# Routing hand-off from the Vector engine to the Tensor engine ahead of the expert loop in the delta-net, pool and MoE block

A Trainium2 kernel in raw Bass, reviewed for correctness before it was run.

## The reference

~~~python
import math, functools
import jax, jax.numpy as jnp
from jax import lax
import numpy as np
D_MODEL = 1024
BATCH = 1
SEQ = 256
DEPTH = 1
CHUNK = 64
DN_HEADS = 8
DN_HEAD_DIM = 64
DN_WIDTH = DN_HEADS * DN_HEAD_DIM
CONV_WIDTH = 4
POOL_GROUPS = 4
POOL_WINDOWS = (2, 4, 8, 16)
POOL_WIDTH = D_MODEL // 2
POOL_GROUP_DIM = POOL_WIDTH // POOL_GROUPS
N_BRANCH = 2
IN_WIDTH = 3 * DN_WIDTH + DN_WIDTH + 2 * DN_HEADS + POOL_WIDTH + N_BRANCH * D_MODEL
N_EXPERTS = 32
TOP_K = 4
D_FF = D_MODEL
SWIGLU_LIMIT = 7.0
SWIGLU_ALPHA = 1.702
NORM_EPS = 1e-6
kernel_name = "hybrid_deltanet_pool_moe_block"
def rms_norm(x, g):
    xf = x.astype(jnp.float32)
    y = xf * lax.rsqrt(jnp.mean(xf * xf, axis=-1, keepdims=True) + NORM_EPS)
    return (y * g.astype(jnp.float32)).astype(x.dtype)
def l2_normalize(t):
    return t * lax.rsqrt(jnp.sum(t * t, axis=-1, keepdims=True) + NORM_EPS)
def causal_depthwise_conv(u, w):
    K = w.shape[0]
    L = u.shape[1]
    up = jnp.pad(u, ((0, 0), (K - 1, 0), (0, 0)))
    return sum(up[:, j:j + L] * w[j] for j in range(K))
def chunked_gated_delta_rule(q, k, v, beta, g):
    B, H, L, dk = q.shape
    dv = v.shape[-1]
    n = L // CHUNK
    rs = lambda t: t.reshape(B, H, n, CHUNK, *t.shape[3:])
    q, k, v, beta, g = rs(q), rs(k), rs(v), rs(beta), rs(g)
    G = jnp.cumsum(g, axis=-1)
    causal = jnp.tril(jnp.ones((CHUNK, CHUNK), dtype=bool))
    strict = jnp.tril(jnp.ones((CHUNK, CHUNK), dtype=bool), -1)
    decay = jnp.exp(jnp.where(causal, G[..., :, None] - G[..., None, :], -jnp.inf))
    kk = jnp.einsum('bhncd,bhned->bhnce', k, k)
    A = jnp.where(strict, beta[..., :, None] * kk * decay, 0.0)
    eye = jnp.eye(CHUNK, dtype=jnp.float32)
    T = lax.linalg.triangular_solve(eye + A, jnp.broadcast_to(eye, A.shape),
                                    left_side=True, lower=True)
    eG = jnp.exp(G)
    W = jnp.einsum('bhnce,bhned->bhncd', T, k * (beta * eG)[..., None])
    U = jnp.einsum('bhnce,bhned->bhncd', T, v * beta[..., None])
    qk = jnp.einsum('bhncd,bhned->bhnce', q, k) * decay
    qg = q * eG[..., None]
    kd = k * jnp.exp(G[..., -1:] - G)[..., None]
    glast = jnp.exp(G[..., -1])
    def step(S, inp):
        Wc, Uc, qkc, qgc, kdc, gc = inp
        v_new = Uc - jnp.einsum('bhcd,bhdv->bhcv', Wc, S)
        o = jnp.einsum('bhcd,bhdv->bhcv', qgc, S) + jnp.einsum('bhce,bhev->bhcv', qkc, v_new)
        S = S * gc[..., None, None] + jnp.einsum('bhcd,bhcv->bhdv', kdc, v_new)
        return S, o
    xs = tuple(jnp.moveaxis(t, 2, 0) for t in (W, U, qk, qg, kd, glast))
    S0 = jnp.zeros((B, H, dk, dv), jnp.float32)
    _, o = lax.scan(step, S0, xs)
    return jnp.moveaxis(o, 0, 2).reshape(B, H, L, dv)
def trailing_mean(u, w):
    L = u.shape[1]
    cs = jnp.cumsum(u.astype(jnp.float32), axis=1)
    cs = jnp.pad(cs, ((0, 0), (w, 0), (0, 0)))
    window_sum = cs[:, w:] - cs[:, :L]
    count = jnp.minimum(jnp.arange(L) + 1, w).astype(jnp.float32)
    return (window_sum / count[None, :, None]).astype(u.dtype)
def multiscale_pool(u, pool_w, pool_scale):
    B, L, _ = u.shape
    ug = u.reshape(B, L, POOL_GROUPS, POOL_GROUP_DIM)
    pooled = jnp.stack([trailing_mean(ug[:, :, i], POOL_WINDOWS[i]) for i in range(POOL_GROUPS)],
                       axis=2) - ug
    y = jnp.einsum('blgc,gcd->blgd', pooled, pool_w)
    return y.reshape(B, L, POOL_WIDTH) * pool_scale
def moe_ffn(h, w_router, b_router, w_gate_up, b_gate_up, w_down, b_down):
    B, L, D = h.shape
    t = h.reshape(B * L, D)
    logits = (t @ w_router + b_router).astype(jnp.float32)
    top_v, top_i = lax.top_k(logits, TOP_K)
    top_w = jax.nn.softmax(top_v, axis=-1)
    comb = jnp.sum(jax.nn.one_hot(top_i, N_EXPERTS, dtype=jnp.float32) * top_w[..., None],
                   axis=1).astype(h.dtype)
    y = jnp.zeros_like(t)
    for e in range(N_EXPERTS):
        gu = t @ w_gate_up[e] + b_gate_up[e]
        gate, up = gu[:, :D_FF], gu[:, D_FF:]
        gate = jnp.minimum(gate, SWIGLU_LIMIT)
        up = jnp.clip(up, -SWIGLU_LIMIT, SWIGLU_LIMIT)
        act = gate * jax.nn.sigmoid(SWIGLU_ALPHA * gate) * (up + 1.0)
        y = y + comb[:, e:e + 1] * (act @ w_down[e] + b_down[e])
    return y.reshape(B, L, D)
def setup_inputs(seed: int = 0) -> dict:
    key = jax.random.key(seed)
    ks = jax.random.split(key, 24)
    f32 = jnp.float32
    nrm = lambda k, shape, s: jax.random.normal(k, shape, f32) * s
    dt = jnp.exp(jax.random.uniform(ks[4], (DEPTH, DN_HEADS), f32,
                                    math.log(1e-3), math.log(1e-1)))
    return {
        "x": jax.random.normal(ks[0], (BATCH, SEQ, D_MODEL), f32),
        "g_mix": 1.0 + nrm(ks[1], (DEPTH, D_MODEL), 0.02),
        "w_in": nrm(ks[2], (DEPTH, D_MODEL, IN_WIDTH), D_MODEL ** -0.5),
        "conv_w": nrm(ks[3], (DEPTH, CONV_WIDTH, 3 * DN_WIDTH), CONV_WIDTH ** -0.5),
        "a_log": jnp.log(jax.random.uniform(ks[5], (DEPTH, DN_HEADS), f32, 1.0, 16.0)),
        "dt_bias": dt + jnp.log(-jnp.expm1(-dt)),
        "dn_norm": 1.0 + nrm(ks[6], (DEPTH, DN_HEAD_DIM), 0.02),
        "w_up_a": nrm(ks[7], (DEPTH, DN_WIDTH, D_MODEL), DN_WIDTH ** -0.5),
        "pool_w": nrm(ks[8], (DEPTH, POOL_GROUPS, POOL_GROUP_DIM, POOL_GROUP_DIM), POOL_GROUP_DIM ** -0.5),
        "pool_scale": 1.0 + nrm(ks[9], (DEPTH, POOL_WIDTH), 0.02),
        "w_up_b": nrm(ks[10], (DEPTH, POOL_WIDTH, D_MODEL), POOL_WIDTH ** -0.5),
        "w_out": nrm(ks[11], (DEPTH, D_MODEL, D_MODEL), D_MODEL ** -0.5),
        "g_ffn": 1.0 + nrm(ks[12], (DEPTH, D_MODEL), 0.02),
        "w_router": nrm(ks[13], (DEPTH, D_MODEL, N_EXPERTS), D_MODEL ** -0.5),
        "b_router": nrm(ks[14], (DEPTH, N_EXPERTS), 0.01),
        "w_gate_up": nrm(ks[15], (DEPTH, N_EXPERTS, D_MODEL, 2 * D_FF), D_MODEL ** -0.5),
        "b_gate_up": nrm(ks[16], (DEPTH, N_EXPERTS, 2 * D_FF), 0.01),
        "w_down": nrm(ks[17], (DEPTH, N_EXPERTS, D_FF, D_MODEL), D_FF ** -0.5),
        "b_down": nrm(ks[18], (DEPTH, N_EXPERTS, D_MODEL), 0.01),
        "g_final": 1.0 + nrm(ks[19], (D_MODEL,), 0.02),
    }
def reference(x, g_mix, w_in, conv_w, a_log, dt_bias, dn_norm, w_up_a, pool_w, pool_scale,
              w_up_b, w_out, g_ffn, w_router, b_router, w_gate_up, b_gate_up, w_down, b_down,
              g_final):
    f32 = jnp.float32
    B, L, D = x.shape
    sizes = [3 * DN_WIDTH, DN_WIDTH, DN_HEADS, DN_HEADS, POOL_WIDTH]
    split_idx = [int(s) for s in np.cumsum(sizes)]
    for l in range(DEPTH):
        h = rms_norm(x, g_mix[l])
        p = h @ w_in[l]
        qkv, z, b_raw, a_raw, u, gates = jnp.split(p, split_idx, axis=-1)
        qkv = jax.nn.silu(causal_depthwise_conv(qkv, conv_w[l]))
        q, k, v = jnp.split(qkv, 3, axis=-1)
        heads = lambda t: t.reshape(B, L, DN_HEADS, DN_HEAD_DIM).transpose(0, 2, 1, 3).astype(f32)
        q = l2_normalize(heads(q)) * (DN_HEAD_DIM ** -0.5)
        k = l2_normalize(heads(k))
        v = heads(v)
        beta = jax.nn.sigmoid(b_raw.astype(f32)).transpose(0, 2, 1)
        g = (-jnp.exp(a_log[l].astype(f32))
             * jax.nn.softplus(a_raw.astype(f32) + dt_bias[l].astype(f32))).transpose(0, 2, 1)
        o = chunked_gated_delta_rule(q, k, v, beta, g).transpose(0, 2, 1, 3)
        o = rms_norm(o, dn_norm[l]) * jax.nn.silu(z.reshape(B, L, DN_HEADS, DN_HEAD_DIM).astype(f32))
        y_a = o.reshape(B, L, DN_WIDTH).astype(x.dtype) @ w_up_a[l]
        y_b = multiscale_pool(u, pool_w[l], pool_scale[l]) @ w_up_b[l]
        gate_a, gate_b = jnp.split(jax.nn.sigmoid(gates), N_BRANCH, axis=-1)
        x = x + (gate_a * y_a + gate_b * y_b) @ w_out[l]
        x = x + moe_ffn(rms_norm(x, g_ffn[l]), w_router[l], b_router[l], w_gate_up[l],
                        b_gate_up[l], w_down[l], b_down[l])
    return rms_norm(x, g_final)
_drawn_inputs = setup_inputs
def setup_inputs(seed=0):
    import zlib
    import numpy as np
    out = dict(_drawn_inputs(seed))
    spreads = {}
    factors = {'dn_norm': 2.827,
     'b_gate_up': 8.0,
     'b_down': 24.017,
     'g_final': 23.0,
     'pool_scale': 3.717,
     'b_router': 3.071}
    for name, (base, spread) in spreads.items():
        noise = np.random.default_rng([zlib.crc32(name.encode()), seed]).standard_normal(out[name].shape)
        drawn = base * np.exp(spread * noise) if base else spread * noise
        out[name] = __import__('jax').numpy.asarray(drawn.astype(out[name].dtype))
    for name, factor in factors.items():
        out[name] = (out[name] * factor).astype(out[name].dtype)
    return out
~~~

## The kernel before

This version deadlocked:

~~~text
DeadlockException: Deadlock detected!
simulate(): machine quiescent with 15 timeline(s) still parked — deadlock:
  core 0 I-1986: parked on DeviceAcquire { device: Engine { engine: PE, component: WAIT_STAGE }, role: OTHER, parts: DeviceParts { mask: 65535, mode: 0 } }
  core 0 I-1986: parked on SemWait { wait: SyncWait { sync_type: semaphore, id: 167, ant_name: Some("route_ready"), wait_mode: sem_ge_imm, wait_value: Some(1), wait_reg: None }, receive_overhead_ns: 29 }
  core 0 I-1987: parked on DeviceAcquire { device: Engine { engine: PE, component: WAIT_STAGE }, role: OTHER, parts: DeviceParts { mask: 65535, mode: 0 } }
  core 0 I-1989: parked on DeviceAcquire { device: Engine { engine: PE, component: WAIT_STAGE }, role: OTHER, parts: DeviceParts { mask: 65535, mode: 0 } }
  core 0 I-2689: parked on SemWait { wait: SyncWait { sync_type: semaphore, id: 168, ant_name: Some("combT_done"), wait_mode: sem_ge_imm, wait_value: Some(1), wait_reg: None }, receive_overhead_ns: 7 }
  core 0 I-2690: parked on DeviceAcquire { device: Engine { engine: DVE, component: WAIT_STAGE }, role: OTHER, parts: DeviceParts { mask: 65535, mode: 0 } }
  core 0 I-2691: parked on DeviceAcquire { device: Engine { engine: DVE, component: WAIT_STAGE }, role: OTHER, parts: DeviceParts { mask: 65535, mode: 0 } }
  core 0 I-2692: parked on DeviceAcquire { device: Engine { engine: DVE, component: WAIT_STAGE }, role: OTHER, parts: DeviceParts { mask: 65535, mode: 0 } }
[cut]
~~~

Parts that the change does not touch are left out, as marked.

~~~python
from contextlib import ExitStack
import concourse.bass as bass
import numpy as np
from concourse import mybir
F32 = mybir.dt.float32
I32 = mybir.dt.int32
ALU = mybir.AluOpType
ACT = mybir.ActivationFunctionType
AX = mybir.AxisListType
P = 128
D = 1024
L = 256
TT = L // P
KD = D // P
HEADS, HD = 8, 64
HP = HEADS // 2
C = 64
NCH = L // C
SLOTS = HP * NCH
HALF = SLOTS // 2
DN = HEADS * HD
TAPS = 4
POOLS = (2, 4, 8, 16)
UPAD = 16
E = 32
TOP_K = 4
F = D
LIMIT, ALPHA = 7.0, 1.702
EPS = 1e-6
CAP = 64
ROUNDS = L // CAP
UNIT = 2 * D
GU_UNITS = KD
WD_UNITS = F // P // 2
LEVELS = (2, 4, 8, 16, 32)
# ... lines 36 to 41 left out
NCONST = _at
# ... lines 43 to 47 left out
NPARAM = _at
MARK, GONE = -3.2e38, -3.3e38
# ... lines 50 to 76 left out
GROUPS = ([("k", K0), ("k", K0 + 256), ("q", Q0), ("q", Q0 + 256), ("v", V0), ("v", V0 + 256),
           ("u", U0), ("u", U0 + 256), ("z", Z0), ("z", Z0 + 256)]
          + [("gb", GB0 + 256 * i) for i in range(4)] + [("ga", GA0 + 256 * i) for i in range(4)])
W_SLOTS = 2
WUSE = ([("in", g) for g in range(14)] + [("pool", 0), ("pool", 1)] + [("ub", i) for i in range(4)]
        + [("in", g) for g in range(14, 18)] + [("ua", i) for i in range(4)]
        + [("wo", i) for i in range(4)])
W_ON_DVE = ("ub", "ua", "wo")
# ... lines 85 to 88 left out
JOBS = ([(n, h) for n in ("KT", "VT", "KK", "KQ", "AT") for h in (0, 1)]
# ... lines 90 to 96 left out
JOB = {j: n for n, j in enumerate(JOBS)}
# ... lines 98 to 135 left out
ORDER = schedule()
# ... lines 137 to 140 left out
def build_program(nc, x, consts, params, w_in, pool_w, w_up_a, w_up_b, w_out, w_router,
                  w_gate_up, b_gate_up, w_down, b_down, g_final, out):
    with ExitStack() as ctx:
        def sb(name, shape, dt=F32):
            return ctx.enter_context(nc.sbuf_tensor(name, shape, dt))
        def sem(name):
            return ctx.enter_context(nc.semaphore(name))
        ps = ctx.enter_context(nc.psum_tensor("ps", [P, 8, 512], F32))
# ... lines 149 to 166 left out
        CP = 4 + L
# ... lines 168 to 176 left out
        LT = [slots(o), slots(0)]
        AT, N = slots(SLOTS * C), slots(2 * SLOTS * C)
        T = gates[:, 0, 0:4].rearrange("p b n -> p (b n)").rearrange("p (s n) -> p s n", s=SLOTS)
        ktok = gates[:, 0, 4:8].rearrange("p b n -> p (b n)").rearrange("p (s n) -> p s n", s=SLOTS)
        WT, U = A, AT
# ... lines 182 to 201 left out
        NPOS = ROUNDS * E + 1
# ... lines 203 to 250 left out
        x2T_done, h2T_ready, logits_done = sem("x2T_done"), sem("h2T_ready"), sem("logits_done")
        soft_in, soft_exp, mask_ready, count_done, route_ready = (
            sem("soft_in"), sem("soft_exp"), sem("mask_ready"), sem("count_done"), sem("route_ready"))
        combT_done, combT_ready, zero_ready = sem("combT_done"), sem("combT_ready"), sem("zero_ready")
        flag_ready = sem("flag_ready")
        dve_step = sem("dve_step")
        act_step = sem("act_step")
# ... lines 258 to 287 left out
        def _(sp):
# ... lines 289 to 343 left out
            with sp.Fori(1, E) as i:
                load_expert(i, i)
            sp.wait_ge(flag_ready, 1)
            over = sp.value_load(flag[0:1, 0:1], min_val=0, max_val=L)
            with sp.If(over > CAP):
# ... lines 349 to 357 left out
        def _(pe):
# ... lines 359 to 370 left out
                                   wring[:, g % W_SLOTS, k, b * P:(b + 1) * P], hT[:, k, :],
                                   start=k == 0, stop=k == KD - 1)
                if b == 1:
                    mm.then_inc(w_done, 1)
            def job(name, h):
                j = JOB[(name, h)]
                if j >= 3:
                    after_job(pe, JOBS[j - 3])
                banks = bank_q((name, h))
                level = name.lstrip("MTN")
                if name in ("WS", "O", "DS"):
                    n = h
                    if name == "WS":
                        pe.wait_ge(s_ready, n)
                    if name == "DS" or name == "O":
                        if n == 0:
                            after_job(pe, ("U", 0))
                            after_job(pe, ("U", 1))
                        else:
                            after_job(pe, ("WS", n))
                    if name == "O" and n == 0:
                        pe.wait_ge(qg_ready, 1)
                    vn = chunk(U, 0) if n == 0 else vnew
                    for hp in range(HP):
                        for q in range(2):
                            r = slice(q * C, (q + 1) * C)
                            o_ = banks[q][:, hp * C:(hp + 1) * C]
                            if name == "WS":
                                mm = pe.matmul(o_, chunk(WT, n)[r, hp], S[r, hp], start=True, stop=True)
                            elif name == "DS":
                                mm = pe.matmul(o_, chunk(kd, n)[r, hp], vn[r, hp], start=True, stop=True)
                            else:
                                if n:
                                    pe.matmul(o_, S[r, hp], chunk(egr, n)[r, hp], start=True, stop=False)
                                mm = pe.matmul(o_, vn[r, hp], chunk(qkT, n)[r, hp], start=n == 0, stop=True)
                    mm.then_inc(dn_pe, 1)
                    return
                if (name, h) == ("KT", 0):
                    pe.wait_ge(normed, HP)
                    pe.wait_ge(rows_diff, 1)
                    pe.wait_ge(rows_exp, 1)
                    pe.wait_ge(norm_sqrt, 2)
                if name == "VT":
                    pe.wait_ge(silu_ready, 6)
                if (name, h) == ("VT", 0):
                    pe.wait_ge(cols_ready, 1)
                if name == "KQ":
                    pe.wait_ge(normed, 2 * HP)
                if name == "AT":
                    after_job(pe, ("KK", h))
                if name[0] == "M":
                    pe.wait_ge(base_ready, 2 * (h + 1))
                    pe.wait_ge(lt_ready, 2 * LEVELS.index(int(level)) + h + 1)
                    if level != "2":
                        after_job(pe, (f"TN{int(level) // 2}", h))
                if name[0:2] in ("TN", "NT"):
                    after_job(pe, (f"M{level}", h))
                    if level != "2":
                        after_job(pe, (f"NT{int(level) // 2}", h))
                if name in ("WT", "U"):
                    after_job(pe, ("NT32", h))
                    pe.wait_ge(tok_scaled, 2 * (h + 1) if name == "WT" else 4 + h + 1)
                for s in range(HALF):
                    sl = h * HALF + s
                    hp, n = sl // NCH, sl % NCH
                    tok = slice(n * C, (n + 1) * C)
                    for q in range(2):
                        r = slice(q * C, (q + 1) * C)
                        lt = LT[LEVELS.index(int(level)) % 2] if name[0] == "M" else None
                        a, b = {
                            "KT": lambda: (kT[r, hp, tok], eye[r]), "VT": lambda: (vT[r, hp, tok], eye[r]),
                            "KK": lambda: (kT[r, hp, tok], kT[r, hp, tok]),
                            "KQ": lambda: (kT[r, hp, tok], qT[r, hp, tok]),
                            "AT": lambda: (A[r, sl], eye[r]), "M": lambda: (lt[r, sl], T[r, sl]),
                            "TN": lambda: (TTm[r, sl], N[r, sl]), "NT": lambda: (N[r, sl], TTm[r, sl]),
                            "WT": lambda: (Kb[r, sl], TTm[r, sl]), "U": lambda: (TTm[r, sl], vtok[r, sl]),
                        }[name.rstrip("0123456789")]()
                        mm = pe.matmul(banks[q][:, s * C:(s + 1) * C], a, b, start=True, stop=True)
                mm.then_inc(dn_pe, 1)
            pe.wait_ge(tables_landed, 32)
            for t in range(TT):
                pe.wait_ge(xn_ready, t + 1)
                for k in range(KD):
                    mm = pe.transpose(ps[:, 2 + 2 * t + k // 4, (k % 4) * P:(k % 4 + 1) * P],
                                      xn[:, t, k * P:(k + 1) * P], ident)
                    if k % 4 == 3:
                        mm.then_inc(xT_done, 1)
            pe.wait_ge(hT_ready, 4)
            def group(g):
                project(g, 0)
                project(g, 1)
            def sums_of_squares(i):
                pe.wait_ge(sq_ready, i + 1)
                if i:
                    pe.wait_ge(norm_sqrt, 1)
                for hp in range(HP):
                    mm = pe.matmul(ps[:, 2 + hp // 2, (hp % 2) * L:(hp % 2 + 1) * L], ones_blk,
                                   sq[:, hp], start=True, stop=True)
                mm.then_inc(sumsq_done, 1)
            group(0)
            pe.wait_ge(small_landed, 48)
            for t in range(TT):
                for k in range(KD):
                    mm = pe.matmul(ps[:, 6, t * 16:t * 16 + 16], hT[:, k, t * P:(t + 1) * P], w_ba[:, k],
                                   start=k == 0, stop=k == KD - 1)
            mm.then_inc(ba_done, 1)
            group(1)
            group(2)
            pe.wait_ge(g_ready, 1)
            pe.wait_ge(decay_act, 1)
            for t in range(TT):
                for r in range(2):
                    n = 2 * t + r
                    for q in range(2):
                        for i, (m, v) in enumerate(((tri, gtok), (ident, beta_t), (ones_blk, gtok))):
                            o_ = ps[q * C:(q + 1) * C, 6, 64 + 16 * i:80 + 16 * i].rearrange(
                                "p (hp n) -> p hp n", hp=HP)[:, :, n]
                            mm = pe.matmul(o_, m[:, r * C:(r + 1) * C],
                                           v[:, t].rearrange("p (hp q) -> p hp q", q=2)[:, :, q],
                                           start=True, stop=True)
            mm.then_inc(cols_done, 1)
            group(3)
            sums_of_squares(0)
            group(4)
            pe.wait_ge(g_ready, 2)
            for hp in range(HP):
                for t in range(TT):
                    for q in range(2):
                        mm = pe.matmul(ps[q * C:(q + 1) * C, 4 + hp // 2,
                                          (hp % 2) * L + t * P:(hp % 2) * L + (t + 1) * P],
                                       ones[:, 0:C], gtri[:, t, 2 * hp + q], start=True, stop=True)
            mm.then_inc(rows_done, 1)
            group(5)
            sums_of_squares(1)
            def up_project(kind, i, w, v):
                bank = bank_free(kind, i)
                for b in range(2):
                    m = 2 * i + b
                    for k in range(4):
                        mm = pe.matmul(ps[:, bank, b * L:(b + 1) * L], w[:, k, m * P:(m + 1) * P],
                                       v[:, k], start=k == 0, stop=k == 3)
                mm.then_inc(w_done, 1)
            for what, *which in ORDER:
                if what == "job":
                    job(*which)
                elif what == "in":
                    project(*which)
                elif what == "pool":
                    i = which[0]
                    bank = bank_free("pool", i)
                    pe.wait_ge(pooled_ready, 4)
                    for g in (2 * i, 2 * i + 1):
                        mm = pe.matmul(ps[:, bank, (g % 2) * L:(g % 2 + 1) * L], poolw[:, g],
                                       ub[:, 0, g, UPAD:], start=True, stop=True)
                    mm.then_inc(w_done, 1)
                elif what == "ub":
                    if which[0] == 0:
                        pe.wait_ge(upb_landed, 16)
                        pe.wait_ge(w_act, wuse("pool", 1)[1])
                    up_project("ub", which[0], upb, ub[:, 1, :, UPAD:])
                elif what == "osum":
                    pe.wait_ge(o_sq, 1)
                    for hp in range(HP):
                        mm = pe.matmul(ps[:, 2 + hp // 2, (hp % 2) * L:(hp % 2 + 1) * L], ones_blk,
                                       sq[:, hp], start=True, stop=True)
                    mm.then_inc(o_sumsq, 1)
            pe.wait_ge(upa_landed, 16)
            pe.wait_ge(o_ready, HP)
            for i in range(4):
                up_project("ua", i, upa, zT)
            pe.wait_ge(wout_landed, 32)
            for i in range(4):
                t, c = i // 2, i % 2
                bank = bank_free("wo", i)
                for k in range(KD):
                    pe.wait_ge(mix_ready, k // 2 + 1)
                    mm = pe.matmul(ps[:, bank, :], gates[:, 0, k, t * P:(t + 1) * P],
                                   wout[:, k, c * 512:(c + 1) * 512], start=k == 0, stop=k == KD - 1)
                mm.then_inc(w_done, 1)
            for t in range(TT):
                pe.wait_ge(xn2_ready, t + 1)
                for k in range(KD):
                    mm = pe.transpose(ps[:, 2 + 2 * t + k // 4, (k % 4) * P:(k % 4 + 1) * P],
                                      xn2[:, t, k * P:(k + 1) * P], ident)
                    if k % 4 == 3:
                        mm.then_inc(x2T_done, 1)
            for t in range(TT):
                pe.wait_ge(h2T_ready, 2 * t + 2)
                for k in range(KD):
                    mm = pe.matmul(ps[:, 6, t * E:(t + 1) * E], h2T[:, k, t * P:(t + 1) * P], wrt[:, k],
                                   start=k == 0, stop=k == KD - 1)
                mm.then_inc(logits_done, 1)
            mask = rt[:, 64:64 + TT * E].rearrange("p (t e) -> p t e", t=TT)
            pe.wait_ge(mask_ready, 1)
            pe.matmul(ps[:, 7, 0:E], cc("before"), mask[:, 0], start=True, stop=True)
            pe.matmul(ps[:, 7, E:2 * E], ones, mask[:, 0], start=True, stop=False)
            pe.matmul(ps[:, 7, E:2 * E], cc("before"), mask[:, 1], start=False, stop=True)
            pe.matmul(ps[0:1, 7, 64:64 + E], ones[:, 0:1], mask[:, 0], start=True, stop=False)
            pe.matmul(ps[0:1, 7, 64:64 + E], ones[:, 0:1], mask[:, 1], start=False, stop=True).then_inc(
                count_done, 1)
            pe.wait_ge(route_ready, 1)
            for t in range(TT):
                mm = pe.transpose(ps[0:E, 6, 128 + t * P:128 + (t + 1) * P], comb[:, t, 0:E], ident)
            mm.then_inc(combT_done, 1)
            pe.wait_ge(combT_ready, 1)
            pe.wait_ge(late_landed, 32)
            def y(t, c):
                return ps[:, 4 + 2 * t + c, :]
            for t in range(TT):
                for c in range(2):
                    pe.matmul(y(t, c), combT[:, t * P:(t + 1) * P], b_dn[:, c * 512:(c + 1) * 512],
                              start=True, stop=False, skip_group_check=True)
            pe.wait_ge(zero_ready, 3)
            def gather(i):
                pe.wait_ge(sel_ready, i + 1)
                for k in range(KD):
                    for t in range(TT):
                        mm = pe.matmul(ps[:, 3, k * CAP:(k + 1) * CAP], xn2[:, t, k * P:(k + 1) * P],
                                       sel[:, t, :], start=t == 0, stop=t == TT - 1)
                mm.then_inc(gathered, 1)
            def scatter():
                for t in range(TT):
                    for c in range(2):
                        r = slice(c * CAP, (c + 1) * CAP)
                        mm = pe.matmul(y(t, c), ctS[r, t * P:(t + 1) * P], outS[r, :],
                                       start=False, stop=False, skip_group_check=True)
                mm.then_inc(scattered, 1)
            def expert(i):
                pe.wait_ge(xe_ready, i + 1)
                pe.wait_ge(gu_read, i)
                pe.wait_ge(bias_landed, 16 * (i + 1))
                for a in range(4):
                    r = slice((a % 2) * CAP, (a % 2 + 1) * CAP)
                    mm = pe.matmul(ps[r, a // 2, :], ones[0:1, 0:CAP], b_gu[:, a * 512:(a + 1) * 512],
                                   start=True, stop=False)
                mm.then_inc(bias_used, 1)
                for k in range(GU_UNITS):
                    pe.wait_ge(gu_landed[k], 16 * (i + 1))
                    for a in range(4):
                        r = slice((a % 2) * CAP, (a % 2 + 1) * CAP)
                        mm = pe.matmul(ps[r, a // 2, :], xe[:, k, :], ring[:, k, a * 512:(a + 1) * 512],
                                       start=False, stop=k == GU_UNITS - 1)
                    mm.then_inc(gu_used, 1)
                pe.wait_ge(selw_ready, i + 1)
                pe.wait_ge(actT_copied, i)
                for t in range(TT):
                    mm = pe.transpose(ps[:, 2, t * P:(t + 1) * P], selw[:, t, :], ident)
                mm.then_inc(ct_done, 1)
                pe.wait_ge(out_copied, i)
                scatter()
                gather(i + 1)
                pe.wait_ge(ct_copied, i + 1)
                pe.wait_ge(act_ready, i + 1)
                for j in range(4):
                    mm = pe.transpose(ps[:, 2, j * P:(j + 1) * P], act_a[:, j * P:(j + 1) * P], ident)
                mm.then_inc(actT_done, 1)
                pe.wait_ge(actT_copied, i + 1)
                pe.wait_ge(xe_ready, i + 2)
                for k in range(KD):
                    if k % 2 == 0:
                        pe.wait_ge(wd_landed[k // 2], 16 * (i + 1))
                    half, j = k // 4, k % 4
                    lhs = actT[:, j * P + half * CAP:j * P + (half + 1) * CAP]
                    for c in range(2):
                        w = ring[:, GU_UNITS + k // 2, (k % 2) * D + c * 512:(k % 2) * D + (c + 1) * 512]
                        mm = pe.matmul(ps[c * CAP:(c + 1) * CAP, 3, :], lhs, w, start=k == 0, stop=k == KD - 1)
                    if k % 2 == 1:
                        mm.then_inc(wd_used, 1)
            gather(0)
            with pe.Fori(0, E) as i:
                expert(i)
            pe.wait_ge(flag_ready, 1)
            over = pe.value_load(flag[0:1, 0:1], min_val=0, max_val=L)
            with pe.If(over > CAP):
                with pe.Fori(E, ROUNDS * E) as i:
                    expert(i)
                pe.wait_ge(out_copied, ROUNDS * E)
            pe.wait_ge(out_copied, E)
            scatter()
        @block.vector
        def _(dve):
            steps = [0]
            def step(ins):
                steps[0] += 1
                ins.then_inc(dve_step, 1)
                dve.wait_ge(dve_step, steps[0])
            def add_scaled(o_, a, s, b, o0=ALU.mult, o1=ALU.add):
                return dve.scalar_tensor_tensor(out=o_, in0=a, scalar=s, in1=b, op0=o0, op1=o1)
            dve.memset(eps_c, EPS).then_inc(zero_ready, 1)
            junk = zT.rearrange("p b n -> p (b n)")
            for t in range(TT):
                dve.wait_ge(x_landed[t], 16)
                step(dve.tensor_tensor_reduce(out=junk, in0=xs[:, t], in1=xs[:, t], scale=1.0, scalar=0.0,
                                              op0=ALU.mult, op1=ALU.add, accum_out=ssx[:, t:t + 1]))
            dve.tensor_scalar(ssx, ssx, 1.0 / D, EPS, ALU.mult, ALU.add).then_inc(ss_ready, 1)
            dve.wait_ge(var_sqrt, 1)
            step(dve.reciprocal(rstd, rstd))
            for t in range(TT):
                dve.tensor_scalar(xn[:, t], xs[:, t], rstd[:, t:t + 1], None, ALU.mult).then_inc(xn_ready, 1)
            dve.wait_ge(tables_landed, 32)
            for t in range(TT):
                for h in range(2):
                    dve.wait_ge(xT_done, 2 * t + h + 1)
                    dve.tensor_tensor(
                        hT[:, 4 * h:4 * h + 4, t * P:(t + 1) * P],
                        ps[:, 2 + 2 * t + h, :].rearrange("p (k n) -> p k n", k=4),
                        bc(pp("gmix")[:, 4 * h:4 * h + 4], P), ALU.mult).then_inc(hT_ready, 1)
            conv = pp("conv").rearrange("p (b j) -> p b j", b=12)
            def convolve(g):
                dve.wait_ge(w_act, g + 1)
                if g == 0:
                    dve.wait_ge(pads_zeroed, 1)
                for b in (2 * g, 2 * g + 1):
                    step(dve.tensor_scalar(cq[:, b], cpad[:, b, 1:1 + L], conv[:, b, 0:1], None, ALU.mult))
                    for j in range(1, TAPS):
                        ins = add_scaled(cq[:, b], cpad[:, b, 1 + j:1 + j + L], conv[:, b, j:j + 1], cq[:, b])
                        if j < TAPS - 1:
                            step(ins)
                    ins.then_inc(conv_ready, 1)
            def silu(g):
                dve.wait_ge(sig_ready, g + 1)
                dve.tensor_tensor(cq[:, 2 * g:2 * g + 2], cq[:, 2 * g:2 * g + 2], sg, ALU.mult).then_inc(
                    silu_ready, 1)
            def normalise(i):
                dve.wait_ge(norm_sqrt, i + 1)
                step(dve.reciprocal(sq, sq))
                for hp in range(HP):
                    v = (kT, qT)[i][:, hp]
                    add_scaled(v, v, (1.0, HD ** -0.5)[i], sq[:, hp], ALU.mult, ALU.mult).then_inc(normed, 1)
            convolve(0)
            dve.wait_ge(ba_done, 1)
            bav = ps[:, 6, 0:32].rearrange("p (t n) -> p t n", t=TT)
            step(dve.tensor_tensor(av, bav[:, :, HEADS:], rep(pp("dtb"), TT), ALU.add))
            add_scaled(ab, av, -1.0, av, ALU.mult, ALU.max).then_inc(ba_read, 1)
            convolve(1)
            silu(0)
            silu(1)
            dve.wait_ge(sp_exp, 1)
            step(add_scaled(sp_, av, 0.0, ab, ALU.max, ALU.add))
            add_scaled(gtok, sp_, -1.0, rep(ea, TT), ALU.mult, ALU.mult).then_inc(g_ready, 1)
            dve.wait_ge(g_ready, 1)
            for t in range(TT):
                ins = dve.tensor_tensor(gtri[:, t], rep(tri, HEADS), bc(gtok[:, t], P), ALU.mult)
            ins.then_inc(g_ready, 1)
            convolve(2)
            dve.wait_ge(cols_done, 1)
            dve.tensor_copy(sm[:, 112:160], ps[:, 6, 64:112]).then_inc(cols_ready, 1)
            dve.wait_ge(cols_ready, 1)
            dve.tensor_tensor(kdf, colL, colG, ALU.subtract).then_inc(cols_ready, 1)
            silu(2)
            convolve(3)
            silu(3)
            dve.wait_ge(cols_exp, 1)
            dve.tensor_tensor(bEG, colB, eG, ALU.mult).then_inc(cols_all, 1)
            normalise(0)
            convolve(4)
            dve.wait_ge(rows_done, 1)
            diff = Kb
            step(dve.tensor_tensor(diff, flat_banks(4, C),
                                   bc(colG, C), ALU.subtract))
            dve.tensor_scalar(F2, diff, 0.0, None, ALU.min).then_inc(rows_diff, 1)
            dve.tensor_scalar(F1, diff, 0.0, None, ALU.max).then_inc(rows_diff, 1)
            silu(4)
            convolve(5)
            silu(5)
            normalise(1)
            dve.wait_ge(rows_exp, 1)
            dve.wait_ge(normed, 2 * HP)
            dve.tensor_tensor(egr, egr, qT.rearrange("p b (n c) -> p (b n) c", c=C), ALU.mult).then_inc(qg_ready, 1)
            dest = {"KT": ktok, "VT": vtok, "AT": AT, "TN": T, "NT": TTm, "WT": WT, "U": U}
            def empty(name, h):
                banks = bank_q((name, h))
                kind = name.rstrip("0123456789")
                dve.wait_ge(dn_pe, JOB[(name, h)] + 1)
                if kind == "WT" and h == 0:
                    dve.wait_ge(lt_ready, 2 * len(LEVELS))
                if kind in dest:
                    ins = dve.tensor_copy(dest[kind][0:C, h * HALF:(h + 1) * HALF],
                                          banks[0].rearrange("p (s n) -> p s n", n=C))
                elif kind == "O":
                    ins = dve.tensor_copy(oT[0:C, :, h * C:(h + 1) * C],
                                          banks[0][:, 0:HP * C].rearrange("p (s n) -> p s n", n=C))
                elif kind in ("WS", "DS"):
                    for q in range(2):
                        r = slice(q * C, (q + 1) * C)
                        v = banks[q][:, 0:HP * C].rearrange("p (s n) -> p s n", n=C)
                        if kind == "WS":
                            ins = dve.tensor_tensor(vnew[r], chunk(U, h)[r], v, ALU.subtract)
                        elif h == 0:
                            ins = dve.tensor_copy(S[r], v)
                        else:
                            ins = dve.tensor_tensor(S[r], Sg[r], v, ALU.add)
                    if kind == "DS":
                        ins.then_inc(s_ready, 1)
                        dve.wait_ge(s_ready, h + 1)
                        ins = dve.tensor_tensor(Sg, S, bc(egl.rearrange("p (hp n) -> p hp n", hp=HP)[
                            :, :, h + 1], C), ALU.mult)
                else:
                    for q in range(2):
                        r = slice(q * C, (q + 1) * C)
                        sl = slice(h * HALF, (h + 1) * HALF)
# ... lines 772 to 868 left out
            step(dve.tensor_reduce(rt[0:1, 490:491], ps[0:1, 7, 64:64 + E], AX.X, ALU.max))
            dve.tensor_copy(flag[0:1, 0:1], rt[0:1, 490:491]).then_inc(flag_ready, 1)
            def build_sel(i):
                for t in range(TT):
# ... lines 873 to 884 left out
            def expert(i):
# ... lines 886 to 898 left out
                empty_gather(i + 1)
            dve.wait_ge(flag_ready, 1)
            dve.wait_ge(combT_done, 1)
            build_sel(0)
# ... lines 903 to 924 left out
        def _(act):
# ... lines 926 to 1050 left out
            with act.Fori(0, E) as i:
                expert(i)
            act.wait_ge(flag_ready, 1)
            over = act.value_load(flag[0:1, 0:1], min_val=0, max_val=L)
            with act.If(over > CAP):
# ... lines 1056 to 1113 left out
INPUTS = ("x", "consts", "params", "w_in", "pool_w", "w_up_a", "w_up_b", "w_out", "w_router",
          "w_gate_up", "b_gate_up", "w_down", "b_down", "g_final")
def kernel(**inputs):
# ... lines 1117 to 1138 left out
    for name in INPUTS:
        v = np.ascontiguousarray(arrays[name])
        launch[f"in_{name}"] = v
        args.append(nc.dram_tensor(f"in_{name}", v.shape, mybir.dt.from_np(v.dtype), kind="ExternalInput").ap())
    out = nc.dram_tensor("out", (L, D), F32, kind="ExternalOutput").ap()
# ... lines 1144 to 1147 left out
~~~

## The change

The Tensor engine has to transpose the combine weights `comb` into PSUM before the biased expert sum begins. It now starts that transpose on `flag_ready`, which the Vector engine raises once routing is finished and the overflow flag has been written. The flag copy is the last routing instruction in Vector program order, so one semaphore covers the weights, the counts and the flag.

~~~diff
--- before.py
+++ after.py
@@ -567,9 +567,9 @@
             pe.matmul(ps[:, 7, E:2 * E], cc("before"), mask[:, 1], start=False, stop=True)
             pe.matmul(ps[0:1, 7, 64:64 + E], ones[:, 0:1], mask[:, 0], start=True, stop=False)
             pe.matmul(ps[0:1, 7, 64:64 + E], ones[:, 0:1], mask[:, 1], start=False, stop=True).then_inc(
                 count_done, 1)
-            pe.wait_ge(route_ready, 1)
+            pe.wait_ge(flag_ready, 1)
             for t in range(TT):
                 mm = pe.transpose(ps[0:E, 6, 128 + t * P:128 + (t + 1) * P], comb[:, t, 0:E], ident)
             mm.then_inc(combT_done, 1)
             pe.wait_ge(combT_ready, 1)
~~~

## The check

The check is the build for the chip, then a run in the instruction-level simulator with its race detector on. The run must end, and the outputs must be finite and agree with the reference within bounds. The ways it can end:

A. it passes
B. a data race: two accesses to the same memory (SBUF, PSUM or DRAM) that nothing orders, a PSUM bank conflict among them
C. a semaphore race: a wait that different increments can meet, or an increment or clear that is not ordered with a wait and can change what the wait sees
D. deadlock or hang: instructions wait on each other for ever, whether the build finds the cycle, the simulator stops, or the run times out
E. NaN or inf turns up in an output or on the way
F. wrong values: finite, but they differ from the reference by more than the check allows
G. a read of memory that was never written or still holds another tile's data, or an access out of bounds
H. the build refuses the kernel: no space, an operand or instruction that the hardware rules do not allow, or a check of the builder such as low-precision accumulation
I. the chip stops the program with an error

## The review, before the run

**What the deadlock shows.** PE was parked on `route_ready >= 1` and DVE on `combT_done >= 1`. In the text shown, `route_ready` appears only in its declaration and in the replaced wait. No increment of it is visible, so the old wait could not be met. `combT_done` is raised only after the transposes that follow that wait, so DVE stopped as a consequence.

**New wait, cycle check.** `flag_ready` is raised by `dve.tensor_copy(flag[0:1, 0:1], rt[0:1, 490:491]).then_inc(flag_ready, 1)`. The visible DVE order is the flag copy, `dve.wait_ge(flag_ready, 1)`, `dve.wait_ge(combT_done, 1)`, then `build_sel(0)`. The increment therefore precedes the DVE wait that depends on PE.

The flag copy needs `count_done`, which PE raises on the matmul just before the new wait. The chain is `mask_ready`, `count_done`, `flag_ready`, `combT_done`, `combT_ready`, with no back edge. A cycle could still come from a second DVE wait on `combT_done` in hidden lines 772–868, before the flag. That would make the visible one redundant, so it is unlikely.

**Counts.** `flag_ready` gets one increment outside any loop, and every visible wait asks for 1. Apart from that increment on DVE, SP, ACT, DVE and PE only read it. PE waits on it a second time before `value_load`, which is harmless. No clear is visible and no rival increment can meet the wait.

**`comb`: write then PE read.** Routing sits in hidden DVE lines before the flag. The flag reduction goes through `step(...)`, which waits on `dve_step`, and the flag copy comes after it. The Trainium skill's PSUM page describes the Vector queue as strict FIFO and says engine-attached increments fire on completion. The kernel already relies on this with `gtri`, where only the last `ins` carries `g_ready`. If DVE writes `comb` before the flag, the new wait covers it. The exposure is a `comb` write on another engine that only `route_ready` ordered.

**`comb`: reuse after the read.** DVE holds `build_sel(0)` behind `combT_done`. That increment sits on the second transpose, and PE completes in order, so both reads are finished.

**PSUM bank 6.** Logits occupy columns 0–63 and the transposes write columns 128–383 on partitions 0–31, so they share a bank and a quadrant. Logits must be consumed before `mask_ready`, hence before `flag_ready`. The bank is next written by `y(1, 0)` with `start=True`, after `combT_ready`.

**PSUM bank 7.** Counts are read by `step(dve.tensor_reduce(rt[0:1, 490:491], ps[0:1, 7, 64:64 + E], AX.X, ALU.max))`, before the flag. Position reads of columns 0–63 belong to the same routing section. `y(1, 1)` overwrites the bank only after `combT_ready`, so the later signal is at least as safe. The count groups open and close in sequence, so no open group loses its accumulate bits.

**Expert loop, newly reached.**
- `gather(i + 1)` needs `sel_ready` 33 at i = 31. DVE would supply `build_sel(0)` plus one per trip, which is 33. `NPOS` is 129, so index 32 is in range.
- Bank 3: `gather(i + 1)` follows `out_copied >= i`, and the down projection follows `xe_ready >= i + 2`.
- Bank 2: the transposes alternate behind `actT_copied` and `ct_copied`.
- The first `scatter()` uses zeroed operands behind `zero_ready >= 3`. Only the `eps_c` increment is visible, so the other two must be in hidden lines.
- 256 tokens × 4 / 32 gives 32 tokens per expert on average against `CAP` = 64, so the overflow branch is probably not taken.

**Shapes and build.** Transpose operands are unchanged: 128×32 into 32×128. The now unused `route_ready` costs one semaphore. Numerics are unchanged.

**Least trust.** The hidden routing section, lines 772–868, deserves the least. The edit is right only if every `comb` write and every bank 6 or 7 read there precedes the flag copy. The visible order supports that.

Chances: A 0.79, B 0.07, C 0.02, D 0.05, E 0.01, F 0.03, G 0.01, H 0.01, I 0.01.

Forecast: A

## The result

The version passed the check.

## Why

**What the two runs decide.** The versions differ in one line on the Tensor engine. With `pe.wait_ge(route_ready, 1)` the simulator stopped with PE parked on `route_ready`. With `pe.wait_ge(flag_ready, 1)` the check passed. That line decides the deadlock.

**Code order.** On PE the wait comes first, then the two transposes of `comb`, then `mm.then_inc(combT_done, 1)`. On DVE the flag copy with `.then_inc(flag_ready, 1)` comes first, then `dve.wait_ge(flag_ready, 1)`, then `dve.wait_ge(combT_done, 1)`, then `build_sel(0)`.

In the old run PE waited for `route_ready`, and DVE (I-2689) waited for `combT_done`, which PE raises only after its own wait. In the new run the flag copy, the only increment of `flag_ready` shown, had to execute before PE could raise `combT_done`. So no DVE wait on `combT_done` stands ahead of the flag copy. The parked DVE wait therefore lies behind the copy, and the one shown there follows `dve.wait_ge(flag_ready, 1)`. The flag was thus already up when the old version stuck, and PE was listening to the wrong semaphore.

**Counts.** The lines shown hold one increment of `flag_ready`, outside any loop, and every visible wait on it asks for 1. If that is the only increment, a PE wait for 2 would park PE again, with DVE behind it on `combT_done` (not run).

**`comb`.** The last visible DVE routing steps are `step(dve.tensor_reduce(rt[0:1, 490:491], ...))` and the flag copy. Writes of `comb` issued earlier on DVE stand ahead of the copy and its increment in the in-order queue. The race detector reported nothing between these writes and the transposes. Raising the flag before the last `comb` write would leave that write and the transposes unordered (not run).

**The reverse edge.** `count_done` is raised by the matmul just ahead of the new wait, and the flag reduction reads its result in `ps[0:1, 7, 64:64 + E]`. A PE wait on `flag_ready` above those matmuls would close a cycle, and so would a DVE wait on `combT_done` above the flag copy (neither run).

**Banks 6 and 7.** The transposes write bank 6 at columns 128–383. `y(1, 0)` and `y(1, 1)` overwrite banks 6 and 7 with `start=True` only after `pe.wait_ge(combT_ready, 1)`. The count reduction on bank 7 ends before the flag is raised, so it precedes both.

**Expert loop.** In the old run PE never reached it. At i = 31 `gather(i + 1)` waits for `sel_ready` 33, which fits `build_sel(0)` plus one per trip. The run ended, so this count closes.

**Not settled.** It is open whether `route_ready` has no increment at all or one placed where the old run did not get to, for example behind the DVE wait; the old run shows only that none fired. The last writer of `comb` and the source of `combT_ready` stand in left-out lines. Nothing printed tells whether the `over > CAP` branch was taken, so its counts may be unexercised.

## On a chip

No chip run is shown. The order of `comb` rests on in-order Vector execution and an increment on a later instruction; the Trainium skill's VectorE page reports that back-to-back Vector instructions do not make a write visible by themselves, and in this code a reduction with its own `dve_step` wait stands between the routing and the flag copy. Whether the overflow branch behaves on a chip is left open by this pass.

## The review in hindsight

The forecast was right. The deciding step was to place the flag copy, `dve.wait_ge(flag_ready, 1)` and `dve.wait_ge(combT_done, 1)` in DVE order and to conclude that "The increment therefore precedes the DVE wait that depends on PE." Together with the chain from `mask_ready` to `combT_ready`, this showed no back edge in the lines printed. It also named one way a cycle could remain, a hidden DVE wait ahead of the flag; the passing run excludes it.

Two steps were looser than they read. "so the old wait could not be met" was drawn from an increment not being visible, while whole sections are left out. The firmer ground was the tool text: PE still parked on `route_ready` at quiescence proves that no increment had fired, and no more.

The remark that 32 tokens per expert on average makes the overflow branch "probably not taken" uses a mean where the branch tests a maximum. It did not make the forecast wrong, but it left the counts of that branch unchecked.

## What to carry to other kernels

When a wait is moved to another semaphore to clear a deadlock, write both engines' streams in code order and check that the new increment precedes every wait of its engine that depends on what the waiter does after its own wait. Then check that the new signal still comes after the completion of every write that the old one was meant to publish, and count its increments against all waits on it. Code behind the old deadlock never ran, so the counts of the loops it reaches need the same care as new code.
